# Transformer layer with recurrent mixer, differential attention and product-key expert retrieval

A Trainium2 kernel in Tile, and a series of changes to it. Each change is traced through the code, then its result is given.

The kernel projects 512 tokens, held as four blocks of 128, through streamed weights. Each fp32 operand is split into an F32R high part made on the scalar engine and a low part made on the vector or GPSIMD engine, and the tensor engine sums three products of these halves in PSUM. The recurrent mixer forms 32-token chunk matrices in `diagonal`, inverts them column by column on the vector engine in `rw_solve`, and carries chunk states in `rw_states`, with shared SBUF slots under the tags `p2` (32) and `p4` (12). Retrieval walks four column groups by four blocks, picks the top 16 per head in `pick`, and defers the index sums to `sum_up`. Tile derives the semaphores from tile accesses, while `behind` adds edges that only fix an order.

## The inputs

The reference program's inputs, by name, type and shape:

~~~text
x: float32 [1, 512, 1024]
p: float32 [1, 1, 512, 256]
positions: int32 [1, 512]
norm_mix_g: float32 [1, 1024]
w_in: float32 [1, 1024, 3328]
lam_q1: float32 [1, 64]
lam_k1: float32 [1, 64]
lam_q2: float32 [1, 64]
lam_k2: float32 [1, 64]
da_subln_g: float32 [1, 128]
rw_mu: float32 [1, 1792]
rw_w0: float32 [1, 512]
rw_w_up: float32 [1, 64, 512]
rw_a0: float32 [1, 512]
rw_a_up: float32 [1, 64, 512]
rw_g_up: float32 [1, 128, 512]
rw_k_k: float32 [1, 512]
rw_k_a: float32 [1, 512]
rw_r_k: float32 [1, 8, 64]
rw_ln_g: float32 [1, 512]
rw_ln_b: float32 [1, 512]
w_out: float32 [1, 1024, 1024]
norm_ffn_g: float32 [1, 1024]
peer_w_q: float32 [1, 1024, 2048]
peer_sub_keys: float32 [1, 8, 2, 128, 128]
peer_u: float32 [1, 16384, 1024]
peer_v: float32 [1, 16384, 1024]
norm_ple_g: float32 [1, 1024]
ple_gate_w: float32 [1, 1024, 1024]
ple_proj_w: float32 [1, 256, 1024]
norm_final_g: float32 [1024]
~~~

## The kernel

This version passes the check below. Parts that the changes do not touch are left out, as marked.

~~~python
import math
from contextlib import ExitStack
import numpy as np
import concourse.bass as bass
import concourse.tile as tile
from concourse import mybir
F32 = mybir.dt.float32
F32R = mybir.dt.float32r
F16 = mybir.dt.float16
I32 = mybir.dt.int32
U32 = mybir.dt.uint32
AF = mybir.ActivationFunctionType
OP = mybir.AluOpType
AX = mybir.AxisListType
PSUM = bass.MemoryType.PSUM
T = 512
D = 1024
NB = 4
KC = 8
RW0 = 1536
LORA0 = 3072
NEG = -3.0e38
MASK = -2.0 ** 127
EPS = 1e-6
LAM_INIT = 0.8 - 0.6 * math.exp(-0.3 * 0)
EXPH = math.exp(-0.5)
NKEY = 128
WEAVE = (0, (1, 1, 1, 1, 1, 1, 0, 0), (1, 1, 1, 1, 1, 1, 0, 0), (1, 1, 1, 1, 1, 1, 0, 0), (1, 1, 1, 1, 1, 1, 0, 0))
PACE = (0, 0, 4, 0)
SUMJ = 3
MARK = "r"
DAP = 4
STEPS = 4
# ... lines 34 to 37 left out
def bcast_row(ap, n):
    return bass.AP(tensor=ap.tensor, offset=ap.offset, ap=[[0, 128], [1, n]])
def by_row(ap):
    return bass.AP(tensor=ap.tensor, offset=ap.offset, ap=[[512, 4], [2048, 32], [1, 512]])
class Kernel:
    def __init__(self, tc, a, dbg=None):
        self.tc, self.nc, self.a = tc, tc.nc, a
        self.dbg = dbg or {}
        self.flip = 0
    def debug(self, name, src, dst=None):
        if name in self.dbg:
            self.nc.sync.dma_start(self.a[name] if dst is None else dst, src)
    def setup(self, base, wp):
        nc = self.nc
        self.wp = wp
        self.ident = base.tile([128, 128], F32, name="ident")
        nc.gpsimd.memset(self.ident, 1.0)
        nc.gpsimd.affine_select(self.ident, self.ident, pattern=[[1, 128]], base=0, channel_multiplier=-1,
                                compare_op=OP.is_equal, fill=0.0)
        self.eps = base.tile([128, 1], F32, name="eps")
        nc.vector.memset(self.eps, EPS)
    def pool(self, ctx, name, bufs=1, **kw):
        if kw.get("space") != bass.MemoryType.DRAM:
            kw["reuse_waits"] = "tile"
        return ctx.enter_context(self.tc.tile_pool(name=name, bufs=bufs, **kw))
    def load_bcast(self, pool, name, n, **kw):
        t = pool.tile([128, n], F32, name="b_" + name, **kw)
        self.nc.sync.dma_start(t, bcast_row(self.a[name], n))
        return t
    def rsqrt(self, pool, x, cols, name):
        nc = self.nc
        half = pool.tile([128, cols], F32, name=name + "h")
        nc.vector.tensor_scalar(half, x, -0.5, None, op0=OP.mult)
        bits = pool.tile([128, cols], I32, name=name + "i")
        nc.vector.tensor_scalar(bits, x.bitcast(I32), 1, None, op0=OP.logical_shift_right)
        guess = pool.tile([128, cols], I32, name=name)
# ... lines 74 to 80 left out
    def rstd(self, pool, ss, n, eps, cols=1, name="rs"):
        r = pool.tile([128, cols], F32, name=name + "m")
        self.nc.vector.tensor_scalar(r, ss, 1.0 / n, eps, op0=OP.mult, op1=OP.add)
        return self.rsqrt(pool, r, cols, name)
    def behind(self, i, first):
        self.tc.add_manual_dep(i.ins, first.ins.name, mybir.DependencyInfo(
            mybir.DependencyClass.NoSync, mybir.DependencyReason.DATA), reason="order")
    def squares(self, scr, h, ss):
        self.behind(self.nc.scalar.activation(scr, h, AF.Square, accum_out=ss), self.last_hi)
    def rms(self, r, ss):
        nc = self.nc
        nc.scalar.activation(r, ss, AF.Sqrt, bias=self.eps, scale=1.0 / D)
        nc.vector.reciprocal(r, r)
    def split_later(self, hi, lo, src, eng=None, g=None):
        nc = self.nc
        eng = eng or nc.vector
        if g is not None and eng is nc.gpsimd:
            eng.tensor_scalar(src, src, g, None, op0=OP.mult)
            g = None
        self.last_hi = nc.scalar.activation(hi, src, AF.Copy, **({} if g is None else {"scale": g}))
        def rest():
            if g is None:
                self.last_lo = eng.tensor_tensor(lo, src, hi.bitcast(F32), op=OP.subtract)
            else:
                self.last_lo = eng.scalar_tensor_tensor(lo, src, g, hi.bitcast(F32), op0=OP.mult, op1=OP.subtract)
        return rest
    def split(self, *args, **kw):
        self.split_later(*args, **kw)()
    def transpose_split(self, psum, xn, hi, lo, t0=0, k_to=0, tag="tp"):
        nc = self.nc
        nk = xn.shape[1] // 128
        for k0 in range(0, nk, 4):
            kn = min(4, nk - k0)
            ps = psum.tile([128, 4, 128], F32, name="tps", tag=tag)
            for k in range(kn):
                nc.tensor.transpose(ps[:, k, :], xn[:, (k0 + k) * 128:(k0 + k + 1) * 128], self.ident)
            d = slice(k_to + k0, k_to + k0 + kn)
            self.split(hi[:, d, t0:t0 + 128], lo[:, d, t0:t0 + 128], ps[:, :kn, :])
    def fetch(self, src, pattern=None):
        raw = self.wp.tile([128, D], F32, name="wraw", tag="raw", bufs=3)
        n = 1
        for x in src.shape[1:]:
            n *= x
        self.nc.sync.dma_start(raw[:, :n] if len(src.shape) == 2 else
                               raw[:, :n].rearrange("p (k n) -> p k n", k=src.shape[1]), src)
        return raw[:, :n]
    def halves_of(self, n):
        whi = self.wp.tile([128, D], F32R, name="whi", tag="hi", bufs=2)
        wlo = self.wp.tile([128, D], F32R, name="wlo", tag="lo", bufs=2)
        return whi[:, :n], wlo[:, :n]
    def halves(self, raw, eng=None):
        whi, wlo = self.halves_of(raw.shape[1])
        self.split(whi, wlo, raw, eng)
        return whi, wlo
    def stream(self, w, c0, n, nk=KC, eng=None, g=None):
        for k in range(0, nk, 2):
            raw = self.fetch(w[k * 128:(k + 2) * 128, c0:c0 + n].rearrange("(k p) n -> p k n", k=2))
# ... lines 138 to 146 left out
    def proj(self, *args, **kw):
        for _ in self.proj_steps(*args, **kw):
            pass
    def proj_steps(self, psum, hi, lo, w, c0, n, consume, nk=KC, eng=None, g=None, among={}):
        nc = self.nc
        accs = [psum.tile([128, 512], F32, name=f"acc{b}", tag="acc", bufs=4) for b in range(NB)]
# ... lines 153 to 166 left out
    def resident(self, pool, w, ks, eng=None, g=None):
        out = []
        for k in ks:
# ... lines 170 to 172 left out
            else:
                hi = pool.tile([128, D], F32R, name=f"rhi{k}")
                lo = pool.tile([128, D], F32R, name=f"rlo{k}")
# ... lines 176 to 178 left out
    def proj_block(self, psum, hi, lo, w, consume, bufs=4):
        for e in range(2):
            self.proj_parts(psum, [(hi, lo, e)], w, [lambda ps: consume(e, ps)], bufs)
    def proj_parts(self, psum, parts, w, consumers, bufs=4):
        nc = self.nc
        outs = [psum.tile([128, 512], F32, name="accr", tag="acc", bufs=bufs) for _ in parts]
# ... lines 185 to 193 left out
    def mixer_consts(self, pool):
        nc, a = self.nc, self.a
        def same_chunk(t, keep_le=None):
            v = t.rearrange("p (c r) -> p c r", c=4)
            nc.gpsimd.affine_select(v, v, pattern=[[-32, 4], [0, 32]], base=0, channel_multiplier=1,
                                    compare_op=OP.is_ge, fill=0.0)
            nc.gpsimd.affine_select(v, v, pattern=[[32, 4], [0, 32]], base=31, channel_multiplier=-1,
                                    compare_op=OP.is_ge, fill=0.0)
            if keep_le == 0:
                nc.gpsimd.affine_select(t, t, pattern=[[1, 128]], base=0, channel_multiplier=-1,
                                        compare_op=OP.is_ge, fill=0.0)
            elif keep_le == 1:
                nc.gpsimd.affine_select(t, t, pattern=[[1, 128]], base=0, channel_multiplier=-1,
                                        compare_op=OP.is_gt, fill=0.0)
            elif keep_le == 2:
                nc.gpsimd.affine_select(t, t, pattern=[[-1, 128]], base=0, channel_multiplier=1,
                                        compare_op=OP.is_gt, fill=0.0)
        self.tri_le = pool.tile([128, 128], F32, name="tri_le")
        nc.gpsimd.memset(self.tri_le, -EXPH)
        same_chunk(self.tri_le, 0)
        self.tri_gt = pool.tile([128, 128], F32, name="tri_gt")
        nc.gpsimd.memset(self.tri_gt, -EXPH)
        same_chunk(self.tri_gt, 2)
        full = self.p2("mask", [128, 2, 128])
        nc.gpsimd.memset(full, 1.0)
        same_chunk(full[:, 0, :], 1)
        same_chunk(full[:, 1, :], 0)
        self.mask2 = pool.tile([128, 2, 32], F32, name="mask2")
        for c in range(4):
            q = slice(32 * c, 32 * c + 32)
            nc.gpsimd.tensor_copy(self.mask2[q], full[q, :, q])
        self.chunk_ind = pool.tile([128, 4], F32, name="chunk_ind")
        nc.gpsimd.memset(self.chunk_ind, -EXPH)
        nc.gpsimd.affine_select(self.chunk_ind, self.chunk_ind, pattern=[[-32, 4]], base=0, channel_multiplier=1,
                                compare_op=OP.is_ge, fill=0.0)
        nc.gpsimd.affine_select(self.chunk_ind, self.chunk_ind, pattern=[[32, 4]], base=31, channel_multiplier=-1,
                                compare_op=OP.is_ge, fill=0.0)
        causal = pool.tile([128, 128], F32, name="causal")
# ... lines 232 to 234 left out
        self.causal = pool.tile([128, 128], F32R, name="causal_r")
        nc.gpsimd.tensor_copy(self.causal, causal)
        self.ident_r = pool.tile([128, 128], F32R, name="ident_r")
        nc.gpsimd.tensor_copy(self.ident_r, self.ident)
        self.w_up = pool.tile([65, 512], F32, name="w_up")
        nc.sync.dma_start(self.w_up[0:64, :], a["rw_w_up"])
        nc.sync.dma_start(self.w_up[64:65, :], a["rw_w0"])
        self.a_up = pool.tile([65, 512], F32, name="a_up")
# ... lines 243 to 247 left out
    def late_consts(self, pool):
        nc, a = self.nc, self.a
        self.g_up = pool.tile([128, 512], F32, name="g_up")
        nc.sync.dma_start(self.g_up, a["rw_g_up"])
        self.ln_g = self.load_bcast(pool, "rw_ln_g", 512)
        self.ln_b = self.load_bcast(pool, "rw_ln_b", 512)
        self.subln = self.load_bcast(pool, "da_subln_g", 128)
        nc.vector.tensor_scalar(self.subln, self.subln, 1.0 - LAM_INIT, None, op0=OP.mult)
    def lambdas(self, pool):
        nc, a = self.nc, self.a
        lam = pool.tile([128, 4, 64], F32, name="lam")
        for i, nme in enumerate(("lam_q1", "lam_k1", "lam_q2", "lam_k2")):
            nc.sync.dma_start(lam[:, i, :], bcast_row(a[nme], 64))
        e = pool.tile([128, 2], F32, name="lame")
        scr = pool.tile([128, 64], F32, name="lams")
# ... lines 263 to 266 left out
        self.nlam = pool.tile([128, 1], F32, name="nlam")
        nc.vector.tensor_sub(self.nlam, e[:, 1:2], e[:, 0:1])
        nc.vector.tensor_scalar(self.nlam, self.nlam, -LAM_INIT, None, op0=OP.add)
    def rope_tables(self, pool, tmp):
        nc, a = self.nc, self.a
        n = NB * 8
        pi32 = tmp.tile([128, NB], I32, name="pi32")
        nc.sync.dma_start(pi32, a["positions"])
        pf = tmp.tile([128, NB], F32, name="posf")
        nc.vector.tensor_copy(pf, pi32)
        freq = tmp.tile([128, 8], F32, name="freq")
# ... lines 278 to 280 left out
        ang = tmp.tile([128, NB, 8], F32, name="ang")
# ... lines 282 to 284 left out
        def f(name):
            return tmp.tile([128, n], F32, name=name)
# ... lines 287 to 295 left out
        MAGIC = 1.5 * 2.0 ** 23
        P = parts(2 * math.pi, 10, 4)
        def reduce(y, name):
            q = f(name + "q")
            nc.vector.tensor_scalar(q, y, 1.0 / (2 * math.pi), MAGIC, op0=OP.mult, op1=OP.add)
            nc.vector.tensor_scalar(q, q, MAGIC, None, op0=OP.subtract)
            for c in P:
                nc.vector.scalar_tensor_tensor(y, q, -c, y, op0=OP.mult, op1=OP.add)
        def high(y, step, name):
            h = f(name)
            m = MAGIC * step
            nc.vector.tensor_scalar(h, y, m, None, op0=OP.add)
            nc.vector.tensor_scalar(h, h, m, None, op0=OP.subtract)
            nc.vector.tensor_sub(y, y, h)
            return h
# ... lines 311 to 326 left out
        self.sin = pool.tile([128, NB, 8], F32, name="sin")
        self.cos = pool.tile([128, NB, 8], F32, name="cos")
# ... lines 329 to 337 left out
    def p2(self, name, shape=(128, 512), dt=F32):
        return self.pages.tile(list(shape), dt, name=name, tag="p2", bufs=32)
    def p4(self, name, shape=(128, 1024), dt=F32):
        return self.pages.tile(list(shape), dt, name=name, tag="p4", bufs=12)
# ... lines 342 to 347 left out
        def consume(b, ps):
            zt[b] = self.p2("z")
            self.last_z = nc.scalar.activation(zt[b][:, :n], ps, AF.Copy, scale=rs[:, b:b + 1])
            if b == NB - 1:
                for x in range(NB):
                    shift(x)
# ... lines 354 to 367 left out
    def rw_keys(self, k):
# ... lines 369 to 373 left out
        nr = sm.tile([128, 8], F32, name="knr")
# ... lines 375 to 380 left out
    def rw_prepare(self, b, psum, r, k, v, kk, lx, st):
# ... lines 382 to 387 left out
        pt = psum.tile([128, 3, 128], F32, name="ptl", tag="tp")
# ... lines 389 to 391 left out
        lw = sm.tile([65, 2, 128], F32, name="lw")
        nc.vector.memset(lw[64:65, :, :], 1.0)
        nc.vector.tensor_copy(lw[0:64, :, :], pt[0:64, 0:2, :])
        st["lg"] = sm.tile([128, 128], F32, name="lg", bufs=NB)
        nc.vector.tensor_copy(st["lg"], pt[:, 2, :])
        p1 = psum.tile([128, 512], F32, name="plw", tag="mm")
# ... lines 398 to 400 left out
        pa = psum.tile([128, 512], F32, name="pla", tag="mm")
# ... lines 402 to 404 left out
        pc = psum.tile([128, 512], F32, name="pcum", tag="mm")
# ... lines 406 to 411 left out
        pr = psum.tile([128, 512], F32, name="prem", tag="mm")
        nc.tensor.matmul(pr, self.tri_gt, sw, start=True, stop=True)
        nc.scalar.activation(e_end, pr, AF.Exp)
        pp = psum.tile([128, 4, 4], F32, name="ppc", tag="tp")
        for m in range(4):
            nc.tensor.matmul(pp[:, m, :], sw[:, m * 128:(m + 1) * 128], self.chunk_ind, start=True, stop=True)
        st["pc"] = sm.tile([128, 4, 4], F32, name="pcc", bufs=NB)
# ... lines 419 to 436 left out
        st["bonus"] = sm.tile([128, 8], F32, name="bonus", bufs=NB)
# ... lines 438 to 447 left out
        for src, dst in ((be, bet), (al, art[:, :, 0, :]), (rt, art[:, :, 1, :]), (kt, ktt)):
            pt = psum.tile([128, 4, 128], F32, name="ptr", tag="tp")
# ... lines 450 to 467 left out
        for x, dram in ((0, self.d_xg[b][:, 512:1024]), (1, self.d_yk[b])):
            pg = psum.tile([128, 8, 64], F32, name="pg", tag="mm")
# ... lines 470 to 476 left out
            yield
    def corners(self):
        return [(i % 2, (i // 2 + 2 * (i % 2)) % 4) for i in range(8)]
    def diagonal(self, psum, lhs, art, name):
        nc = self.nc
        ps = [psum.tile([128, 4, 2, 32], F32, name="psA", tag="mm") for s in range(2)]
        for m in range(4):
            for s, c in self.corners():
                q, d = slice(64 * s, 64 * s + 64), slice(32 * c, 32 * c + 32)
                nc.tensor.matmul(ps[s][d, m, :, :], lhs[q, m * 128 + 32 * c:m * 128 + 32 * c + 32], art[q, m, :, d],
                                 start=True, stop=True)
        a = self.p2(name, [128, 8, 2, 32])
        for s in range(2):
            self.anchor = nc.vector.tensor_tensor(
                a[:, s:8:2, :, :], ps[s], self.mask2[:, None, :, :].to_broadcast([128, 4, 2, 32]), op=OP.mult)
        return a
    def rw_solve(self, half):
        nc = self.nc
        u = self.p4("sol_u", [128, 32, 32])
        x, pr = (self.p2(y, [128, 16, 32]) for y in ("sol_x", "sol_p"))
        uf, xf = (y.rearrange("p s t -> p (s t)") for y in (u, x))
        nc.gpsimd.memset(x, 0.0)
        for par in range(2):
            q = slice(64 * par, 64 * par + 64)
            nc.sync.dma_start(uf[q], self.ad[half])
            nc.gpsimd.memset(xf[q, par:512:34], 1.0)
        nc.gpsimd.memset(uf[:, 0:1024:33], 1.0)
        for t in range(1, 32):
            n, m = (t + 1) // 2, t + 1
            self.behind(nc.vector.tensor_tensor(pr[:, :n, :m], x[:, :n, :m],
                                                u[:, None, :m, t].to_broadcast([128, n, m]), op=OP.mult), self.anchor)
            nc.vector.tensor_reduce(x[:, :n, t], pr[:, :n, :m], axis=AX.X, op=OP.add)
            yield
        td = self.td[half]
        for par in range(2):
            dst = bass.AP(tensor=td.tensor, offset=td.offset + 32 * par, ap=[[1024, 64], [64, 16], [1, 32]])
            nc.sync.dma_start(dst, x[64 * par:64 * par + 64])
    def rw_solved(self, b, st, post, psum):
        nc = self.nc
        tt = self.p4("tt", [128, 8, 128])
        nc.gpsimd.memset(tt, 0.0)
        for c in range(4):
            q = slice(32 * c, 32 * c + 32)
            td = self.td[b // 2]
            src = bass.AP(tensor=td.tensor, offset=td.offset + (b % 2 * 32 + c * 8) * 1024,
                          ap=[[32, 32], [1024, 8], [1, 32]])
            nc.sync.dma_start(tt[q, :, 32 * c:32 * c + 32], src)
        xg = self.p4("xg", [128, 2, 512])
        nc.sync.dma_start(xg.rearrange("p x c -> p (x c)"), self.d_xg[b])
        st["bh"], st["yk"] = self.p2("bhr"), self.p2("ykr")
        nc.sync.dma_start(st["bh"], by_row(self.d_bh[b]))
        nc.sync.dma_start(st["yk"], self.d_yk[b])
        st["bk"], st["uv"] = self.p4("bk", [128, 4, 4, 64]), self.p4("uv", [128, 4, 4, 64])
        for par in range(2):
            o = 64 * par
            for dst, x in ((st["bk"][o:o + 32], self.d_bh[b]), (st["bk"][o + 32:o + 64], self.d_kh[b]),
                           (st["uv"][o + 32:o + 64], self.d_v[b])):
                nc.sync.dma_start(dst.rearrange("p c m i -> p (c m) i"), bass.AP(tensor=x.tensor, offset=x.offset + o,
                                                                                 ap=[[2048, 32], [128, 16], [1, 64]]))
        wu = post.tile([128, 2, 8, 64], F32, name="wu", bufs=2)
        for q in range(2):
            ps = psum.tile([128, 4, 2, 64], F32, name="pwu", tag="mm")
            for h in range(4):
                d = slice((4 * q + h) * 64, (4 * q + h) * 64 + 64)
                nc.tensor.matmul(ps[:, h, :, :], tt[:, 4 * q + h, :], xg[:, :, d], start=True, stop=True)
            nc.scalar.activation(wu[:, :, 4 * q:4 * q + 4, :], ps.rearrange("p h x v -> p x h v"), AF.Copy)
        st["wu"] = wu
        for c in range(4):
            for par in range(2):
                nc.sync.dma_start(st["uv"][64 * par:64 * par + 32, c], wu[32 * c:32 * c + 32, 1, par::2, :])
        mt = self.p4("mt", [128, 4, 4, 64])
        for c in range(4):
            q = slice(32 * c, 32 * c + 32)
            pm = psum.tile([128, 4, 96], F32, name="pmt", tag="mm")
            for h in range(8):
                m, o = h // 2, slice(64 * (h % 2), 64 * (h % 2) + 64)
                nc.tensor.matmul(pm[o, m, 0:64], wu[q, 0, h, :], st["bh"][q, h * 64:h * 64 + 64],
                                 start=True, stop=True)
            for h in range(8):
                m, o = h // 2, slice(64 * (h % 2), 64 * (h % 2) + 64)
                nc.tensor.matmul(pm[o, m, 64:96], wu[q, 0, h, :], st["ab"][q, h, 1, :], start=True, stop=True)
            nc.scalar.activation(mt[:, c, :, :], pm[:, :, 0:64], AF.Copy)
            nc.vector.tensor_tensor(st["rtT"][:, :, q], pm[:, :, 64:96], st["rtT"][:, :, q], op=OP.add)
        st["mt"] = mt
        st["rp"] = st["rtT"]
    def rw_states(self, b, st, s_in, psum):
        nc = self.nc
        st["s"] = []
        s = s_in
        for c in range(4):
            st["s"].append(s)
            if b == NB - 1 and c == 3:
                break
            ps = psum.tile([128, 4, 64], F32, name="pst", tag="tp")
            last = s is None
            for h in range(8):
                m, o = h // 2, 64 * (h % 2)
                nc.tensor.matmul(ps[o:o + 64, m, :], st["bk"][o:o + 64, c, m, :], st["uv"][o:o + 64, c, m, :],
                                 start=(m == 0), stop=last and m == 3, skip_group_check=True)
            new = self.p2("state", [128, 4, 64])
            if s is None:
                nc.vector.tensor_copy(new, ps)
            else:
                for h in range(8):
                    m, o = h // 2, 64 * (h % 2)
                    nc.tensor.matmul(ps[o:o + 64, m, :], st["mt"][o:o + 64, c, m, :], s[o:o + 64, m, :],
                                     start=False, stop=(m == 3), skip_group_check=True)
                nc.vector.tensor_tensor(new, s, st["pc"][:, :, c, None].to_broadcast([128, 4, 64]), op=OP.mult)
                nc.vector.tensor_tensor(new, ps, new, op=OP.add)
            s = new
            yield
        st["after"] = s
    def rw_out(self, b, st, psum, out):
        nc = self.nc
        sm = self.small
        p3 = psum.tile([128, 512], F32, name="plg", tag="mm")
# ... lines 593 to 602 left out
        py = [psum.tile([128, 4, 64], F32, name="py", tag="mm") for par in range(2)]
# ... lines 604 to 618 left out
        mean = sm.tile([128, 8], F32, name="mean")
# ... lines 620 to 624 left out
        var = sm.tile([128, 8], F32, name="var")
# ... lines 626 to 632 left out
    def da_prepare(self, b, z, zT, psum):
# ... lines 634 to 638 left out
        m = self.small.tile([128, 4, 8, 8], F32, name="ropem")
# ... lines 640 to 645 left out
        pt = psum.tile([128, 4, 128], F32, name="ptq", tag="tp")
# ... lines 647 to 655 left out
    def da_block(self, b, qT, kT, vs, psum, out):
# ... lines 657 to 660 left out
        st = sm.tile([128, 4, 4], F32, name="sm")
        for h in range(4):
            pq = self.p4("pexp", [128, 2, 512])
            p = [pq[:, 0], pq[:, 1]]
            ps = [psum.tile([128, 512], F32, name="psS", tag="acc", bufs=4) for c in range(2)]
# ... lines 666 to 678 left out
            f = sm.tile([128, 1], F32, name="smf")
# ... lines 680 to 682 left out
            pt = psum.tile([128, 4, 128], F32, name="pta", tag="tp")
# ... lines 684 to 691 left out
        po = psum.tile([128, 4, 128], F32, name="po", tag="acc", bufs=4)
        ss = sm.tile([128, 4], F32, name="oss")
        r0 = sm.tile([128, 4], F32, name="osr")
# ... lines 695 to 719 left out
                def eat(ps):
                    o = self.p2("pp")
                    self.nc.scalar.activation(o, ps, AF.Copy)
                    self.nc.sync.dma_start(self.pd[b][:, 512 * e:512 * e + 512], o)
                self.proj_parts(psum, [(hi[:, :, s], lo[:, :, s], e)], w, [eat])
                yield
    def mixers(self, ocat_pool, psum):
        tc, nc, a = self.tc, self.nc, self.a
        w = a["w_in"]
        with ExitStack() as ctx:
            dram = self.pool(ctx, "mx_dram", space=bass.MemoryType.DRAM)
            self.ad = [dram.tile([64, 1024], F32, name=f"ad{i}") for i in range(2)]
            self.td = [dram.tile([64, 1024], F32, name=f"td{i}") for i in range(2)]
            self.d_xg = [dram.tile([128, 1024], F32, name=f"d_xg{b}") for b in range(NB)]
            self.d_bh, self.d_kh, self.d_v, self.d_yk = ([dram.tile([128, 512], F32, name=f"d_{x}{b}") for b in range(NB)]
# ... lines 735 to 739 left out
            hi = act.tile([128, KC, T], F32R, name="uhi")
            lo = act.tile([128, KC, T], F32R, name="ulo")
            g = cpool.tile([128, KC], F32, name="g_mix")
            nc.sync.dma_start(g, a["norm_mix_gT"])
            rs = cpool.tile([128, NB], F32, name="r_mix")
            self.pages = self.pool(ctx, "mx_pages")
            ssx = cpool.tile([128, NB], F32, name="ss_mix")
            def columns(k):
                xt = self.p4("xt", [128, 2, T])
                nc.sync.dma_start(xt, a["xT"][k * 128:(k + 2) * 128, :].rearrange("(k p) t -> p k t", k=2))
                self.split(hi[:, k:k + 2], lo[:, k:k + 2], xt)
            def square(b):
                x = self.p4("xb")
                nc.sync.dma_start(x, a["x"][b * 128:b * 128 + 128, :])
                self.squares(x, x, ssx[:, b:b + 1])
            def row_scales():
                self.rms(rs, ssx)
# ... lines 757 to 762 left out
            for tag, c0, n in (("k", 512, 512), ("l", 1536, 256), ("r", 0, 512), ("v", 1024, 512)):
                z, consume = self.shift_group(rs, (lambda: self.small.tile([128, 256], F32, name="zsl", bufs=NB))
# ... lines 765 to 773 left out
            def eat_z(b, ps):
                zd[b] = p2("z")
                nc.scalar.activation(zd[b], ps, AF.Copy, scale=rs[:, b:b + 1])
            def eat_v(b, ps):
                vs[b] = p2("dav")
                nc.scalar.activation(vs[b], ps, AF.Copy, scale=rs[:, b:b + 1])
# ... lines 780 to 803 left out
            ocat = [ocat_pool.tile([128, D], F32, name=f"ocat{b}") for b in range(NB)]
            ocat_pool.first = [ocat_pool.tile([128, KC, 128], F32R, name=f"o{x}0") for x in ("hi", "lo")]
# ... lines 806 to 816 left out
            def da():
                for b in range(NB):
                    yield from self.da_block(b, qT[b], kT, vs, psum, ocat[b][:, 0:512])
# ... lines 820 to 839 left out
    def out_proj(self, ocat, first, h, ss, psum):
        nc, a = self.nc, self.a
        with ExitStack() as ctx:
# ... lines 843 to 847 left out
            for b in range(NB):
                T_of[b] = first if b == 0 else [act.tile([128, KC, 128], F32R, name=f"o{x}{b}") for x in ("hi", "lo")]
# ... lines 850 to 853 left out
                def eat(b, e, ps):
                    d = slice(512 * e, 512 * e + 512)
                    nc.vector.tensor_tensor(h[b][:, d], ps, h[b][:, d], op=OP.add)
                    scr = act.tile([128, 512], F32, name="sqo", bufs=2)
                    nc.scalar.activation(scr, h[b][:, d], AF.Square, accum_out=ss[:, b, e:e + 1])
# ... lines 859 to 863 left out
    def top16(self, tmp, src, n, vals, idx):
        nc = self.nc
        nc.vector.max(vals[:, 0:8], src)
        nc.vector.max_index(idx[:, 0:8], vals[:, 0:8], src)
        rest = tmp.tile([128, n], F32, name=f"rest{n}", bufs=2)
        nc.vector.match_replace(rest, vals[:, 0:8], src, NEG)
        nc.vector.max(vals[:, 8:16], rest)
        nc.vector.max_index(idx[:, 8:16], vals[:, 8:16], rest)
    def retrieve(self, hi, lo, pool):
        tc, nc, a = self.tc, self.nc, self.a
        self.sels = []
        ids = [pool.tile([128, 8, 16], F32, name=f"ids{b}") for b in range(NB)]
        best = [pool.tile([128, 8, 16], F32, name=f"best{b}") for b in range(NB)]
# ... lines 877 to 880 left out
        with ExitStack() as ctx:
# ... lines 882 to 884 left out
            keys = qp.tile([128, 16, 128], F32, name="keys", bufs=1)
            nc.sync.dma_start(keys, a["sub_keys"])
            num = qp.tile([128, n], F16, name="num", bufs=1)
            nc.gpsimd.iota(num, pattern=[[1, n]], base=0, channel_multiplier=0,
                           allow_small_or_imprecise_dtypes=True)
            with ExitStack() as c2:
                psum = self.pool(c2, "q_psum", 4, space=PSUM)
                for cg in range(4):
                    accs = [psum.tile([128, 512], F32, name=f"accq{j}", tag="acc") for j in range(4)]
                    for k, whi, wlo in self.stream(a["peer_w_q"], cg * 512, 512, eng=nc.gpsimd if cg else nc.vector):
                        for j in range(4):
                            q = slice(j * 128, j * 128 + 128)
                            nc.tensor.matmul(accs[j], whi[:, q], hi[:, k, :], start=(k == 0), stop=False)
                            nc.tensor.matmul(accs[j], whi[:, q], lo[:, k, :], start=False, stop=False)
                            nc.tensor.matmul(accs[j], wlo[:, q], hi[:, k, :], start=False, stop=(k == KC - 1))
                    qT = qp.tile([128, 4, T], F32, name="qTp")
                    for j in range(4):
                        nc.scalar.activation(qT[:, j, :], accs[j], AF.Copy)
                    for b in (1, 2, 3, 0):
                        ps = sc.tile([128, 4, 128], F32, name="psc")
                        for j in range(4):
                            nc.tensor.matmul(ps[:, j, :], qT[:, j, b * 128:b * 128 + 128], keys[:, 4 * cg + j, :],
                                             start=True, stop=True)
                        self.pick(b, cg, ps, tmp, num, n, runs, ids, best)
            self.sum_up()
            for b in (1, 2, 3, 0):
                g = best[b]
                mx = tmp.tile([128, 8], F32, name="gmx")
                nc.vector.tensor_copy(mx, g[:, :, 0])
                nc.vector.tensor_tensor(g, g, mx[:, :, None].to_broadcast([128, 8, 16]), op=OP.subtract)
                nc.scalar.activation(g, g, AF.Exp)
                sm = tmp.tile([128, 8], F32, name="gsm")
                nc.vector.tensor_reduce(sm, g, axis=AX.X, op=OP.add)
                nc.vector.reciprocal(sm, sm)
                nc.vector.tensor_tensor(g, g, sm[:, :, None].to_broadcast([128, 8, 16]), op=OP.mult)
        return ids, best
    def pick(self, b, cg, ps, tmp, num, n, runs, ids, best):
        nc = self.nc
        sv = tmp.tile([128, 2, 2, 16], F32, name="sv")
        si = tmp.tile([128, 2, 2, 16], U32, name="si")
        for j in range(4):
            self.top16(tmp, ps[:, j, :], 128, sv[:, j // 2, j % 2, :], si[:, j // 2, j % 2, :])
            if j == SUMJ:
                self.sum_up()
        sf = tmp.tile([128, 2, 2, 16], F32, name="sf")
        nc.vector.tensor_copy(sf, si)
        row = tmp.tile([128, 2, 16], F32, name="srow")
        nc.scalar.activation(row, sf[:, :, 0, :], AF.Copy, scale=float(NKEY))
        cand = tmp.tile([128, 2, n], F32, name="cand")
        cid = tmp.tile([128, 2, n], F32, name="cid")
        for i, ni, nj, at in runs:
            shape = [128, 2, ni, nj]
            nc.gpsimd.tensor_tensor(cand[:, :, at:at + ni * nj].rearrange("p h (i j) -> p h i j", j=nj),
                                    sv[:, :, 0, i:i + ni, None].to_broadcast(shape),
                                    sv[:, :, 1, None, 0:nj].to_broadcast(shape), op=OP.add)
            for h in range(2):
                if nj == 1:
                    nc.scalar.activation(cid[:, h, at:at + ni], row[:, h, i:i + ni], AF.Identity,
                                         bias=sf[:, h, 1, 0:1])
                else:
                    for r in range(ni):
                        nc.scalar.activation(cid[:, h, at + r * nj:at + (r + 1) * nj], sf[:, h, 1, 0:nj], AF.Identity,
                                             bias=row[:, h, i + r:i + r + 1])
        pos = tmp.tile([128, 2, 16], U32, name="pos")
        for j in range(2):
            self.top16(tmp, cand[:, j, :], n, best[b][:, 2 * cg + j, :], pos[:, j, :])
        p16 = tmp.tile([128, 2, 16, 2], F16, name="p16")
        nc.vector.tensor_copy(p16, pos[:, :, :, None].to_broadcast([128, 2, 16, 2]))
        oh = tmp.tile([128, 2, 16, n], F16, name="oh1")
        for j in range(2):
            nc.vector.tensor_tensor(oh[:, j].rearrange("p k (c d) -> p k c d", d=2),
                                    num.rearrange("p (c d) -> p c d", d=2)[:, None].to_broadcast([128, 16, n // 2, 2]),
                                    p16[:, j, :, None, :].to_broadcast([128, 16, n // 2, 2]), op=OP.is_equal)
        for j in range(2):
            sel = tmp.tile([128, 16, n], F32, name="sel")
            nc.gpsimd.tensor_tensor(sel, oh[:, j], cid[:, j, None, :].to_broadcast([128, 16, n]), op=OP.mult)
            self.sels.append((ids[b][:, 2 * cg + j, :], sel))
    def sum_up(self):
        for x, sel in self.sels:
            self.nc.vector.tensor_reduce(x, sel, axis=AX.X, op=OP.add)
        self.sels = []
    def peer(self, outer, acc0, hdram, rp, hi, lo, xn0, u2, close):
        tc, nc, a = self.tc, self.nc, self.a
        NT = T - 128
        GS = 2.0 ** 14
        GRP, TB, AHEAD, ROWS = 64, 8, 42, 4
        PRE = 18
        PR = 4
        PT = PR * NT // GRP
        PAGE = PR * NT
        NQ = NT // TB
        flat = "p h k -> p (h k)"
        with ExitStack() as ctx:
# ... lines 978 to 981 left out
            ahead = [dram.tile([128, NT], F32, name=f"ahead{n}") for n in range(AHEAD)]
            def fetch(tick):
                kind, c = tick
                src = a["ple_gate_w"][c * 128:(c + 1) * 128, :] if kind == "T" else a["peer_uT"][c].rearrange("p k j -> p (k j)") if kind == "H" else \
                    a["peer_v"][c * 128:c * 128 + 128, :]
                weights[tick] = self.fetch(src)
            def halves(tick, eng=nc.vector):
                kind, c = tick
                raw = weights[tick]
                weights[tick] = self.halves_of(raw.shape[1])
                if kind == "T":
                    return self.split_later(*weights[tick], raw, nc.vector, g_ple[:, c:c + 1])
                return self.split_later(*weights[tick], raw, eng)
            def hidden(c, psum, among=()):
                whi, wlo = weights.pop(("H", c))
                ps = psum.tile([128, NT], F32, name="phid", tag="hid")
# ... lines 998 to 1004 left out
                if c < AHEAD:
                    g = rp.tile([128, D], F32, name="row", bufs=ROWS)[:, :NT]
                else:
                    g = cp.tile([128, NT], F32, name="gelu", bufs=3)
# ... lines 1009 to 1013 left out
            def recall(c):
                if c < AHEAD:
                    cs[c] = cp.tile([128, NT], F32, name="gelu", bufs=3)
                    nc.sync.dma_start(cs[c], ahead[c])
# ... lines 1018 to 1025 left out
            for i in range(3):
                fetch(ticks[i])
            def run_ahead(upto, eng=nc.vector):
                for i in range(nahead[0], upto):
                    fetch(ticks[i + 3])
                    halves(ticks[i], eng)()
                    hidden(ticks[i][1], ps_h)
                nahead[0] = max(nahead[0], upto)
# ... lines 1034 to 1039 left out
            gates = self.pool(ctx, "pe_gates").tile([128, PAGE + GRP * NT], F32, name="gates")
# ... lines 1041 to 1043 left out
            ij = cst.tile([128, 2, NT, 2], F16, name="ij")
            ghi = cst.tile([128, NT, 2], F16, name="ghi")
            glo = cst.tile([128, NT, 2], F16, name="glo")
            iot = cst.tile([128, 128], F16, name="iot")
            nc.gpsimd.iota(iot, pattern=[[1, 128]], base=0, channel_multiplier=0,
                           allow_small_or_imprecise_dtypes=True)
            idx = cst.tile([128, 128], I32, name="idx")
            hid0 = ids[1].rearrange(flat)
            g_ple = outer_small.tile([128, KC], F32, name="g_ple")
            nc.sync.dma_start(g_ple, a["norm_ple_gT"])
            for b in range(1, NB):
                s = slice((b - 1) * 128, b * 128)
                pt = ps_a.tile([128, 2, 128], F32, name="ptg", tag="g")
                for i, src in enumerate((ids[b], gate[b])):
                    nc.tensor.transpose(pt[:, i, :], src.rearrange(flat), self.ident)
                it = rp.tile([128, D], F32, name="row", bufs=ROWS)[:, :NT].bitcast(I32)
# ... lines 1060 to 1069 left out
            def gate_hot(grp, q):
                jj = gp.tile([128, TB, 128], F16, name="jj", tag="jj")
                gi = gp.tile([128, 2, TB, GRP], F16, name="gi", tag="gi")
                i0 = grp * GRP
                s = slice(q * TB, q * TB + TB)
                def spread(v, n):
                    return v[:, s, None, :].to_broadcast([128, TB, n // 2, 2])
                def pairs(x):
                    return x.rearrange("p t (n d) -> p t n d", d=2)
                def count(c0, n):
                    return iot[:, c0:c0 + n].rearrange("p (n d) -> p n d", d=2)[:, None].to_broadcast([128, TB, n // 2, 2])
# ... lines 1081 to 1086 left out
            def gate_dense(grp, at, jj, gi, psum):
                ps = psum.tile([128, TB, GRP], F32, name="pg", tag="g")
                for t in range(TB):
                    for i in range(2):
                        nc.tensor.matmul(ps[:, t], jj[:, t], gi[:, i, t], start=i == 0, stop=i == 1)
                o = second[:, :, at // PT, at % PT:at % PT + TB] if grp else first[:, :, at:at + TB]
                nc.scalar.activation(o, ps.rearrange("p t i -> p i t"), AF.Copy)
            def weigh(c):
                g = cs.pop(c)
                if c < GRP:
                    nc.vector.tensor_tensor(g, g, first[:, c], op=OP.mult)
                else:
                    gm = g.rearrange("p (m t) -> p m t", t=PT)
                    nc.vector.tensor_tensor(gm, gm, second[:, c - GRP], op=OP.mult)
                cs[c] = g
            def weighed(c):
                g = cs[c]
                chi = cp.tile([128, NT], F32R, name="chi")
                clo = cp.tile([128, NT], F32R, name="clo")
                self.split(chi, clo, g, g=1.0 / GS)
                cs[c] = chi, clo
            def combine(c, psum, among=()):
                vhi, vlo = weights.pop(("V", c))
                chi, clo = cs.pop(c)
                for b in range(NB - 1):
                    s = slice(b * 128, b * 128 + 128)
                    if c == 0:
                        for e in range(2):
                            outs[b, e] = psum.tile([128, 512], F32, name=f"po{b}{e}", tag=f"po{b}{e}")
# ... lines 1116 to 1130 left out
            def issue(upto):
                while state["issued"] < min(upto, len(queue)):
# ... lines 1133 to 1136 left out
                    row = rp.tile([128, D], F32, name="row", bufs=ROWS)
# ... lines 1138 to 1166 left out
            with tc.manual_schedule():
                hot, res, first_T = [], [], []
                def first_half(e, tag):
                    hilo = [gp.tile([128, 4, 128], F32R, name=f"t{x}0", tag=x) for x in ("jj", "gi")]
                    self.transpose_split(ph, acc0[:, 512 * e:512 * e + 512], *hilo, tag=tag)
                    first_T.append(hilo)
# ... lines 1173 to 1177 left out
                for i in range(AHEAD, len(ticks)):
                    kind, n = ticks[i]
                    fetch((ticks + [("T", k) for k in range(3)])[i + 3])
                    if i + 3 >= len(ticks):
                        r = rp.tile([128, D], F32, name="row", bufs=ROWS)
# ... lines 1183 to 1215 left out
    def tail(self, psum, h, outs, first, g, begun):
        tc, nc, a = self.tc, self.nc, self.a
        with ExitStack() as ctx:
# ... lines 1219 to 1225 left out
            for k in range(3, KC):
                raws[k] = act.tile([128, D], F32, name=f"graw{k}")
                nc.sync.dma_start(raws[k], gate[k * 128:(k + 1) * 128, :])
            gf = self.load_bcast(act, "norm_final_g", D)
            pp = [act.tile([128, D], F32, name=f"pp{b}") for b in range(NB)]
            for b in range(NB):
                nc.sync.dma_start(pp[b], self.pd[b])
            rs = act.tile([128, NB], F32, name="r_ple")
            hs = [first] + [[act.tile([128, KC, 128], F32R, name=f"t{x}{b}") for x in ("hi", "lo")]
                            for b in range(1, NB)]
            ss = [act.tile([128, 4], F32, name=f"ssf{b}") for b in range(NB)]
            accs = {}
            banks = iter([f"po{b}{e}" for b in (0, 1, 2, 0, 1) for e in range(2)])
            def weight(k, eng=None):
                w[k] = [act.tile([128, D], F32R, name=f"g{x}{k}") for x in ("hi", "lo")]
                self.split(*w[k], raws[k], eng, g=g[:, k:k + 1])
            def add(b):
                for e in range(2):
                    d = slice(512 * e, 512 * e + 512)
                    nc.vector.tensor_tensor(h[b][:, d], outs[b - 1, e], h[b][:, d], op=OP.add)
            def squares(b):
                ssb = tmp.tile([128, 1], F32, name="ss")
                nc.scalar.activation(tmp.tile([128, D], F32, name="sqs", bufs=1), h[b], AF.Square, accum_out=ssb)
                self.rms(rs[:, b:b + 1], ssb)
            def part(b, c0, n, ks, order):
                for k in ks:
                    if k == order[0]:
                        accs[b, c0] = psum.tile([128, 512], F32, name="accr", tag=next(banks))[:, :n]
# ... lines 1254 to 1258 left out
            def eat(b, c0, n, i):
                d = slice(c0, c0 + n)
                sg = tmp.tile([128, 512], F32, name="psg")[:, :n]
                last = nc.scalar.activation(sg, accs.pop((b, c0)), AF.Sigmoid, scale=rs[:, b:b + 1])
                if (b, c0 + n) == (NB - 1, D):
                    self.behind(nc.scalar.activation(tmp.tile([128, 1], F32, name="early"), self.eps, AF.Sqrt), last)
# ... lines 1265 to 1267 left out
            def finish(b, n):
                r = tmp.tile([128, 1], F32, name="ssr")
# ... lines 1270 to 1274 left out
                for e in range(2):
                    d = slice(512 * e, 512 * e + 512)
                    o = tmp.tile([128, 512], F32, name="fout")
                    nc.vector.scalar_tensor_tensor(o, h[b][:, d], r, gf[:, d], op0=OP.mult, op1=OP.mult)
                    nc.sync.dma_start(a["out"][b * 128:b * 128 + 128, d], o)
            def turn(b):
                for e, tag in enumerate(("hid", "g")):
                    self.transpose_split(psum, h[b][:, 512 * e:512 * e + 512], *hs[b], k_to=4 * e, tag=tag)
# ... lines 1283 to 1313 left out
    def build(self):
        nc, a = self.nc, self.a
        with ExitStack() as ctx:
# ... lines 1317 to 1319 left out
            self.pd = [dram.tile([128, D], F32, name=f"pd{b}") for b in range(NB)]
            octx = ExitStack()
            class Late:
                pool = None
                def tile(s, *args, **kw):
                    s.pool = s.pool or self.pool(octx, "ocat", side="right")
                    return s.pool.tile(*args, **kw)
# ... lines 1327 to 1331 left out
            h = [hp.tile([128, D], F32, name="h0")]
            ss = hp.tile([128, NB, 2], F32, name="ss_ffn")
            hctx = ExitStack()
            hx = self.pool(hctx, "hx")
            h += [hx.tile([128, D], F32, name=f"h{b}") for b in range(1, NB)]
# ... lines 1337 to 1342 left out
            hd = [dram.tile([128, D], F32, name=f"hd{b}") for b in range(1, NB)]
            with ExitStack() as c2:
                sp = self.pool(c2, "ffn", side="right")
                dhi = sp.tile([128, KC, T - 128], F32R, name="u2dhi")
                dlo = sp.tile([128, KC, T - 128], F32R, name="u2dlo")
                xn0 = sp.tile([128, D], F32, name="xn0")
                qctx = ExitStack()
                qp = self.pool(qctx, "u2", side="right")
                hi = qp.tile([128, KC, T], F32R, name="u2hi")
                lo = qp.tile([128, KC, T], F32R, name="u2lo")
                with ExitStack() as c3:
                    psum = self.pool(c3, "n2_ps", 2, space=PSUM)
                    for b in range(NB):
                        r = inp.tile([128, 1], F32, name="r")
                        nc.vector.tensor_add(r, ss[:, b, 0:1], ss[:, b, 1:2])
                        self.rms(r, r)
                        xn = xn0 if b == 0 else inp.tile([128, D], F32, name="xn")
# ... lines 1360 to 1372 left out
    def arr(n):
        return np.ascontiguousarray(np.asarray(inputs[n]))
    def c(x):
        return np.ascontiguousarray(x)
# ... lines 1377 to 1403 left out
def kernel(**inputs):
# ... lines 1405 to 1409 left out
    for n, v in laid.items():
        arrays[f"in_{n}_dram"] = v
        aps[n] = nc.dram_tensor(f"in_{n}_dram", v.shape, mybir.dt.from_np(v.dtype), kind="ExternalInput").ap()
    aps["out"] = nc.dram_tensor("out_0_dram", (T, D), F32, kind="ExternalOutput").ap()
# ... lines 1414 to 1418 left out
~~~

## The check

Each version is built for the chip and then run in the instruction-level simulator with its race detector on. The run must end, and the outputs must be finite and agree with the reference within bounds. A version can fail by a data race (a PSUM bank conflict among them), a semaphore race, a deadlock, NaN or inf, wrong values, a read of memory that it has not written, or a refusal by the build. The simulator fills memory that was never written with NaN and refuses most reads of bytes that still belong to an earlier tile. Tile gives a tile its slot at its first write; tiles of one tag take their slots in the order in which the code first writes them, while other ready work may be reordered; a deadlock over slots is found when the kernel is built.

## Change 1, to the kernel above

~~~diff
--- before.py
+++ after.py
@@ -503,7 +503,7 @@
         nc.gpsimd.memset(uf[:, 0:1024:33], 1.0)
         for t in range(1, 32):
             n, m = (t + 1) // 2, t + 1
-            self.behind(nc.vector.tensor_tensor(pr[:, :n, :m], x[:, :n, :m],
+            (self.behind if half == 2 else (lambda i, j: i))(nc.vector.tensor_tensor(pr[:, :n, :m], x[:, :n, :m],
                                                 u[:, None, :m, t].to_broadcast([128, n, m]), op=OP.mult), self.anchor)
             nc.vector.tensor_reduce(x[:, :n, t], pr[:, :n, :m], axis=AX.X, op=OP.add)
             yield
@@ -900,7 +900,7 @@
                     qT = qp.tile([128, 4, T], F32, name="qTp")
                     for j in range(4):
                         nc.scalar.activation(qT[:, j, :], accs[j], AF.Copy)
-                    for b in (1, 2, 3, 0):
+                    for b in range(NB):
                         ps = sc.tile([128, 4, 128], F32, name="psc")
                         for j in range(4):
                             nc.tensor.matmul(ps[:, j, :], qT[:, j, b * 128:b * 128 + 128], keys[:, 4 * cg + j, :],
@@ -934,7 +934,7 @@
         cid = tmp.tile([128, 2, n], F32, name="cid")
         for i, ni, nj, at in runs:
             shape = [128, 2, ni, nj]
-            nc.gpsimd.tensor_tensor(cand[:, :, at:at + ni * nj].rearrange("p h (i j) -> p h i j", j=nj),
+            nc.vector.tensor_tensor(cand[:, :, at:at + ni * nj].rearrange("p h (i j) -> p h i j", j=nj),
                                     sv[:, :, 0, i:i + ni, None].to_broadcast(shape),
                                     sv[:, :, 1, None, 0:nj].to_broadcast(shape), op=OP.add)
             for h in range(2):
~~~

The change drops the ordering edge from each `rw_solve` multiply to `self.anchor`, walks the query blocks as 0 to 3 and forms `cand` on the vector engine. Two things are to be checked: whether the solve's multiplies, free of that edge, leave an order in which every shared slot is released, and whether each `sel` in `self.sels` is summed into its `ids[b]` before its slot is rewritten.

`self.ad` and `self.td` have two entries, so `half` is 0 or 1, `half == 2` is never true, and all 31 multiplies lose an edge of class `NoSync`. Data still orders the solve: step t reads the column of `x` that the reduce of step t - 1 wrote. `x` takes its slot at its memset, `u` at its load, `pr` at the multiply of t = 1; the other 30 multiplies write a tile already held. First writes under `p2` stay in code order and each tile keeps its last reader, so waits are only taken away and no circle can form.

Each `pick` appends two pairs `(ids[b][:, 2 * cg + j, :], sel)`, which carry their own destination. The next `pick` sums them at `j == SUMJ`, ahead of its own two `sel` writes, and the call after the loops takes the last two pairs, now block 3's. Every reuse thus follows its reduce, whatever the block order.

Both inputs of `cand` are slices of `sv` over all 128 partitions, so they start in one quadrant, as the Trainium skill (VectorE: DVE Perf Modes) advises.

Verdict: it passes the check.

Result: the version passed the check.

## Change 2, to the kernel above

~~~diff
--- before.py
+++ after.py
@@ -100,7 +100,11 @@
         self.last_hi = nc.scalar.activation(hi, src, AF.Copy, **({} if g is None else {"scale": g}))
         def rest():
             if g is None:
-                self.last_lo = eng.tensor_tensor(lo, src, hi.bitcast(F32), op=OP.subtract)
+                n = src.shape[-1]
+                step = n // 4 if eng is nc.gpsimd and len(src.shape) == 2 and n == D else n
+                for c in range(0, n, step):
+                    s = (slice(None),) * (len(src.shape) - 1) + (slice(c, c + step),)
+                    self.last_lo = eng.tensor_tensor(lo[s], src[s], hi[s].bitcast(F32), op=OP.subtract)
             else:
                 self.last_lo = eng.scalar_tensor_tensor(lo, src, g, hi.bitcast(F32), op0=OP.mult, op1=OP.subtract)
         return rest
@@ -906,18 +910,20 @@
                             nc.tensor.matmul(ps[:, j, :], qT[:, j, b * 128:b * 128 + 128], keys[:, 4 * cg + j, :],
                                              start=True, stop=True)
                         self.pick(b, cg, ps, tmp, num, n, runs, ids, best)
+                        if cg == 3:
+                            self.softmax(best[b], tmp)
             self.sum_up()
-            for b in (1, 2, 3, 0):
-                g = best[b]
-                mx = tmp.tile([128, 8], F32, name="gmx")
-                nc.vector.tensor_copy(mx, g[:, :, 0])
-                nc.vector.tensor_tensor(g, g, mx[:, :, None].to_broadcast([128, 8, 16]), op=OP.subtract)
-                nc.scalar.activation(g, g, AF.Exp)
-                sm = tmp.tile([128, 8], F32, name="gsm")
-                nc.vector.tensor_reduce(sm, g, axis=AX.X, op=OP.add)
-                nc.vector.reciprocal(sm, sm)
-                nc.vector.tensor_tensor(g, g, sm[:, :, None].to_broadcast([128, 8, 16]), op=OP.mult)
         return ids, best
+    def softmax(self, g, tmp):
+        nc = self.nc
+        mx = tmp.tile([128, 8], F32, name="gmx")
+        nc.vector.tensor_copy(mx, g[:, :, 0])
+        nc.vector.tensor_tensor(g, g, mx[:, :, None].to_broadcast([128, 8, 16]), op=OP.subtract)
+        nc.scalar.activation(g, g, AF.Exp)
+        sm = tmp.tile([128, 8], F32, name="gsm")
+        nc.vector.tensor_reduce(sm, g, axis=AX.X, op=OP.add)
+        nc.vector.reciprocal(sm, sm)
+        nc.vector.tensor_tensor(g, g, sm[:, :, None].to_broadcast([128, 8, 16]), op=OP.mult)
     def pick(self, b, cg, ps, tmp, num, n, runs, ids, best):
         nc = self.nc
         sv = tmp.tile([128, 2, 2, 16], F32, name="sv")
@@ -934,7 +940,7 @@
         cid = tmp.tile([128, 2, n], F32, name="cid")
         for i, ni, nj, at in runs:
             shape = [128, 2, ni, nj]
-            nc.gpsimd.tensor_tensor(cand[:, :, at:at + ni * nj].rearrange("p h (i j) -> p h i j", j=nj),
+            nc.vector.tensor_tensor(cand[:, :, at:at + ni * nj].rearrange("p h (i j) -> p h i j", j=nj),
                                     sv[:, :, 0, i:i + ni, None].to_broadcast(shape),
                                     sv[:, :, 1, None, 0:nj].to_broadcast(shape), op=OP.add)
             for h in range(2):
~~~

The change cuts wide GPSIMD low-half subtractions into four column pieces, runs each block's softmax right after its last `pick`, and forms `cand` on the vector engine. Two things are to be checked: whether the pieces cover all of `lo` and the final `last_lo` serves every use of it, and whether `best[b]` holds all eight heads, unscaled, when `softmax` starts and is not rewritten afterwards.

`step` is 256 only for a two-dimensional `src` of 1024 columns on GPSIMD, and `range(0, 1024, 256)` gives starts 0, 256, 512 and 768. The pieces tile all 1024 columns without overlap. In every other case `step` equals `n`, so one pass covers the whole operand at its own rank. A scaled GPSIMD source is rewritten in place before `g = None`, so the pieces read the same scaled `src` as `hi` did. After a cut, `last_lo` is the piece at column 768. It is only an instruction handle: readers of `lo` are ordered by Tile's tracking of the tile, which covers all four writes.

`cg` is the outer loop, and `pick(b, cg, ...)` fills rows `2 * cg + j` of `best[b]` for j of 0 and 1. When `cg == 3` returns for a block, rows 0 to 7 are all written, unscaled. No later `pick` has that `b`, and the pending `sum_up` writes only `ids`. Inside `pick`, the reads of `vals` stand before the call, and `cand` on the vector engine still lies between the filling of `sv` and its own `top16`.

Verdict: it passes the check.

Result: the version passed the check.

## Change 3, on top of change 1

~~~diff
--- before.py
+++ after.py
@@ -547,17 +547,20 @@
         mt = self.p4("mt", [128, 4, 4, 64])
         for c in range(4):
             q = slice(32 * c, 32 * c + 32)
-            pm = psum.tile([128, 4, 96], F32, name="pmt", tag="mm")
+            pm = psum.tile([128, 4, 64], F32, name="pmt", tag="mm")
             for h in range(8):
-                m, o = h // 2, slice(64 * (h % 2), 64 * (h % 2) + 64)
-                nc.tensor.matmul(pm[o, m, 0:64], wu[q, 0, h, :], st["bh"][q, h * 64:h * 64 + 64],
+                m, o = h // 2, 64 * (h % 2)
+                nc.tensor.matmul(pm[o:o + 64, m, :], wu[q, 0, h, :], st["bh"][q, h * 64:h * 64 + 64],
                                  start=True, stop=True)
-            for h in range(8):
-                m, o = h // 2, slice(64 * (h % 2), 64 * (h % 2) + 64)
-                nc.tensor.matmul(pm[o, m, 64:96], wu[q, 0, h, :], st["ab"][q, h, 1, :], start=True, stop=True)
-            nc.scalar.activation(mt[:, c, :, :], pm[:, :, 0:64], AF.Copy)
-            nc.vector.tensor_tensor(st["rtT"][:, :, q], pm[:, :, 64:96], st["rtT"][:, :, q], op=OP.add)
+            nc.scalar.activation(mt[:, c, :, :], pm, AF.Copy)
         st["mt"] = mt
+        pr = psum.tile([128, 4, 128], F32, name="prp", tag="mm")
+        for m in range(4):
+            for par, c in self.corners():
+                o, q = slice(64 * par, 64 * par + 64), slice(32 * c, 32 * c + 32)
+                nc.tensor.matmul(pr[o, m, q], wu[q, 0, 2 * m + par, :], st["ab"][q, 2 * m + par, 1, :],
+                                 start=True, stop=True)
+        nc.vector.tensor_tensor(st["rtT"], pr, st["rtT"], op=OP.add)
         st["rp"] = st["rtT"]
     def rw_states(self, b, st, s_in, psum):
         nc = self.nc
~~~

The change narrows `pm` to 64 columns and moves the `rtT` correction into one PSUM tile `pr`, filled after the loop in `corners()` order and added once. Two things are to be checked: whether matmuls from different row groups of `wu` never write the same bank and quadrant of `pr` at once, and whether every region of `pr` receives its matching product before the add into `rtT`.

`pr` is 4 by 128 fp32 per partition, 2048 bytes, exactly one PSUM bank. The stationary operand `wu[q, 0, 2 * m + par, :]` starts at partition 32c, so `c` sets the row group, while `par` sets the output half `o`. `corners()` yields (0, 0), (1, 2), (0, 1) and so on. For m = 0 the first matmul uses row group 0 and writes partitions 0 to 63, columns 0 to 31. The third uses the row group at partition 32 and writes the same partitions, columns 32 to 63. No line puts a wait between them. The Trainium skill (TensorE: Matmul & The Clock Gate) has matmuls on different row groups run concurrently, and its PSUM page leaves it to software to keep different row tiles off one bank and quadrant. Disjoint columns do not separate them, so the two writes race in the bank of `pr`.

Coverage does hold: for each of four `m`, `par` 0 meets c = 0, 1, 2, 3 and `par` 1 meets 2, 3, 0, 1, with head `2 * m + par`, and the add reads `pr` after all 32. The collision comes before that add.

Verdict: it fails with a data race.

Result: the version failed with a data race.

~~~text
PsumBankConflict: PSUM bank conflict (core 0): PE WRITE(prp_2787) and the earlier PE WRITE(prp_2787) both use PSUM bank 6, partitions 0-31, and nothing orders them: the earlier instruction is PE instruction #1388 and engine PE is only synchronized with PE instructions through #1378. PSUM collision: two Tensor Engine matmuls from different row tiles (stationary operands at SBUF partitions 0 and 32, tiling mode 32x64) write the same PSUM bank quadrant (partitions 0-63 and 0-63) without ordering. The PE array runs different row tiles of one tiling mode concurrently; on trn2 this is NRT error 1004 (PSUM_COLLISION) at 4 or more fp32 columns per matmul and silently wrong sums at 1-2 columns. Order the two with a semaphore wait, or put them on different banks. (neuron-cc's scheduler fences such pairs, in a pass concourse does not run; Tile serializes the accesses to each PSUM bank.)
[cut]
~~~
